# A change to a kernel

A Trainium2 kernel in raw Bass. Each change is traced through the code before it is run; then its result is given, and at the end why.

## The inputs

From the reference program:

~~~python
D_MODEL = 1024
BATCH = 1
SEQ = 256
DEPTH = 2
HEAD_DIM = 64
N_SB_HEADS = 8
N_MOBA_HEADS = 8
N_ATT_HEADS = N_SB_HEADS + N_MOBA_HEADS
ATT_W = N_ATT_HEADS * HEAD_DIM
SB_QBLOCK = 128
MOBA_BLOCK = 256
MOBA_TOPK = 3
MOBA_QBLOCK = 32
N_RET_HEADS = 4
RET_DK = D_MODEL // N_RET_HEADS
RET_DV = 2 * RET_DK
RET_QK_W = N_RET_HEADS * RET_DK
RET_V_W = N_RET_HEADS * RET_DV
RET_CHUNK = 128
D_FF = -(-8 * D_MODEL // 768) * 256
ROPE_THETA = 10000.0
NORM_EPS = 1e-6
GN_EPS = 1e-5
NEG = -1e30
N_EVEN = (DEPTH + 1) // 2
N_ODD = DEPTH // 2
CONV_WIDTH = 512
CONV_GROUPS = 8
CONV_K = 3
MLA_HEADS = 8
MLA_Q_LORA = 256
MLA_KV_LORA = 128
MLA_NOPE = 64
MLA_ROPE = 32
MLA_V = 64
MLA_QK = MLA_NOPE + MLA_ROPE
DIL_PATTERNS = ((128, 1), (512, 4), (2048, 16))
DIL_GROUPS = len(DIL_PATTERNS)
DIL_HEADS = 8
DIL_HEAD_DIM = 64
DIL_WIDTH = DIL_HEADS * DIL_HEAD_DIM
N_BRANCH = 3
Q_BLOCK = 128
EPS = 1e-6
SPLIT_POINTS = tuple(int(v) for v in np.cumsum(SPLIT_SIZES)[:-1])
def setup_inputs(seed=0):
    out = dict(first_inputs(seed))
    for name, value in second_inputs(seed + 1).items():
        if name != "x":
            out[name + "_2"] = value
    return out
def setup_inputs(seed=0):
    import zlib
    import numpy as np
    out = dict(_drawn_inputs(seed))
    spreads = {}
    factors = {'norm_g_2': 2.719,
     'b_gate_2': 2.784,
     'conv_b_2': 6.39,
     'q_a_norm_g_2': 8.0,
     'kv_a_norm_g_2': 8.0,
     'mla_q_norm_g_2': 8.0,
     'mla_k_norm_g_2': 8.0,
     'dil_q_norm_g_2': 8.0,
     'dil_k_norm_g_2': 8.0}
    for name, (base, spread) in spreads.items():
        noise = np.random.default_rng([zlib.crc32(name.encode()), seed]).standard_normal(out[name].shape)
        drawn = base * np.exp(spread * noise) if base else spread * noise
        out[name] = jnp.asarray(drawn.astype(out[name].dtype))
    for name, factor in factors.items():
        out[name] = (out[name] * factor).astype(out[name].dtype)
    return out
~~~

## The kernel

This version passes the check below. Parts that the changes do not touch are left out, as marked.

~~~python
from contextlib import ExitStack
import numpy as np
import concourse.bass as bass
from concourse import mybir
D = 1024
T = 256
P = 128
KT = D // P
HD = 64
D_FF = 2816
FT = D_FF // P
EPS = 1e-6
# ... lines 13 to 15 left out
B_QKV = 0
# ... lines 17 to 19 left out
B_RET = B_DOWN0 + FT
# ... lines 21 to 23 left out
B_HYB = B_DOWN1 + FT
HYB_BLOCKS = 88 + 12 + 8
N_BLOCKS = B_HYB + LAYERS2 * HYB_BLOCKS
G_QKV = 0
# ... lines 28 to 30 left out
G_RET = G_DOWN0 + 8
# ... lines 32 to 34 left out
G_HYB = G_DOWN1 + 8
HYB_TILES = 88 + 24 + 8
# ... lines 37 to 49 left out
L_DQ = L_KVA + 1
L_DK = L_DQ + 3
LC = L_DK + 3
N_COLS = C_HYB + LAYERS2 * LC
H_BZ, H_DQ, H_DV, H_CZ, H_A = 4, 8, 32, 44, 48
H_MERGE = 64
H_WO = 100
DIL = (1, 4, 16)
# ... lines 58 to 69 stand in the diff
    BESIDE[0 if _n < 3 else _n - 2 if _n < 18 else 16].append(H_CZ + _n)
TAKEN = [BESIDE[0][:1], BESIDE[0][1:]] + BESIDE[1:17]
# ... lines 72 to 80 left out
class Ring:
    def __init__(self, slots, base=0):
        self.slots, self.base, self.n = slots, base, 0
    def next(self):
        n = self.n
        self.n += 1
        freed = self.base + (n - self.slots + 1 if n >= self.slots else 0)
        return n % self.slots, freed, self.base + n + 1
class Chain:
    def __init__(self, eng, sem):
        self.eng, self.sem, self.n = eng, sem, 0
# ... lines 92 to 95 left out
    def wait(self, n=None):
# ... lines 97 to 103 left out
def build(nc, a, out):
# ... lines 105 to 111 left out
    with ctx:
        def sb(name, shape, dt=fp32, stack=ctx):
            return stack.enter_context(nc.sbuf_tensor(name, shape, dt))
        def sem(name):
            return ctx.enter_context(nc.semaphore(name))
# ... lines 117 to 123 left out
        whi = sb("whi", [P, 4, 1024], f32r)
        wlo = sb("wlo", [P, 4, 1024], f32r)
        rstd = sb("rstd", [P, T])
        cols = sb("cols", [P, N_COLS])
        lcol = sb("lcol", [P, LC])
        nq = sb("nq", [P, 3])
        mod = sb("mod", [P, 96])
        modA = sb("modA", [P, 8])
        ident = sb("ident", [P, P])
# ... lines 133 to 135 left out
        G = ctx.enter_context(nc.psum_tensor("G", [P, 2, 512], fp32))
        S = ctx.enter_context(nc.psum_tensor("S", [P, 3, 512], fp32))
        Tp = ctx.enter_context(nc.psum_tensor("Tp", [P, 2, 512], fp32))
# ... lines 139 to 144 left out
        att = ExitStack()
        sqk = sb("sqk", [P, 8, T], stack=att)
# ... lines 147 to 153 stand in the diff
        pr = sb("pr", [P, 2, 384], stack=att)
        pt = sb("pt", [P, 2, 384], stack=att)
# ... lines 156 to 167 stand in the diff
        adrow = sb("adrow", [P, 2, 512], stack=start)
        start.close()
# ... lines 170 to 172 left out
        af = sb("af", [P, 2, T], stack=ffn)
        ffn.close()
# ... lines 175 to 181 stand in the diff
        rsin = sb("rsin", [P, T], stack=ret)
        dec = sb("dec", [P, 4, T], stack=ret)
        rmu = sb("rmu", [P, T], stack=ret)
        yr = sb("yr", [P, 16, 2 * T], f32r, stack=ret)
# ... lines 186 to 193 left out
        dqk = sb("dqk", [P, 24, T], stack=second)
        dv = sb("dv", [P, 2, 1536], stack=second)
        qkT = sb("qkT", [96, 8, 2 * T], stack=second)
# ... lines 197 to 208 left out
        at = sb("at", [P, 4, T], stack=second)
# ... lines 210 to 237 left out
        qks = sb("qks", [P, 2, 2, 8 * 96], stack=sq2)
        sq2.close()
# ... lines 240 to 245 stand in the diff
        ss_done = sem("ss_done")
        ln_done = sem("ln_done")
# ... lines 248 to 251 left out
        s_done, s_free = sem("s_done"), sem("s_free")
        t_done, t_free = sem("t_done"), sem("t_free")
# ... lines 254 to 256 left out
        in_x, in_cols, in_const, in_att = sem("in_x"), sem("in_cols"), sem("in_const"), sem("in_att")
# ... lines 258 to 261 left out
        rows_done, rows_copied = sem("rows_done"), sem("rows_copied")
# ... lines 263 to 273 left out
        d_sq, d_rs, d_norm = sem("d_sq"), sem("d_rs"), sem("d_norm")
# ... lines 275 to 285 left out
        def gslot(g):
            return G[:, g % 2, 0:T]
# ... lines 288 to 291 left out
        def taken(g, r4=0):
            return g // 4 + 1 + r4
# ... lines 294 to 317 left out
        def _(pool):
# ... lines 319 to 329 left out
            with pool.Fori(0, LAYERS2) as l:
                for j in range(24):
                    head, grp = j // 3, j % 3
# ... lines 333 to 338 left out
        def _(pe):
            def run(b, g, n_out, k_of, moving, b4=0, g4=0, each_k=None, half=None):
                t = 0
                for m in range(n_out):
                    if g + m >= 2:
                        pe.wait_ge(slot_free[(g + m - 2) % 4], taken(g + m - 2) + g4)
                    o = gslot(g + m)
                    for k in range(k_of):
                        c = t % 8
                        slot = (b + t // 8) % 4
                        if c == 0:
                            pe.wait_ge(w_lo, b + t // 8 + 1 + 4 * b4)
# ... lines 351 to 353 left out
                        wh, wl = whi[:, slot, c * P:(c + 1) * P], wlo[:, slot, c * P:(c + 1) * P]
# ... lines 355 to 358 left out
                        if t % 8 == 0:
                            ins.then_inc(blk_done, 1)
# ... lines 361 to 366 stand in the diff
                    pe.wait_ge(slot_free[(g + n - 2) % 4], taken(g + n - 2) + g4)
                pe.wait_ge(w_lo, b + 2 + 4 * b4)
                for k in range(KT):
# ... lines 370 to 375 left out
                for n in range(2):
# ... lines 377 to 381 left out
                    ins.then_inc(blk_done, 1)
            def run_first(half):
                for k in range(4 * half, 4 * half + 4):
                    pe.wait_ge(hi_ready, k + 1)
                    pe.wait_ge(h_ready, k + 1)
                    for n in range(4):
# ... lines 388 to 390 left out
                        wh, wl = whi[:, n, k * P:(k + 1) * P], wlo[:, n, k * P:(k + 1) * P]
# ... lines 392 to 429 left out
            s_ring, t_ring, o_ring = Ring(3), Ring(2), Ring(1)
            def use_s():
                slot, freed, _ = s_ring.next()
                if not (isinstance(freed, int) and freed == 0):
                    pe.wait_ge(s_free, freed)
                return slot
            def use_t():
                slot, freed, _ = t_ring.next()
                if not (isinstance(freed, int) and freed == 0):
                    pe.wait_ge(t_free, freed)
                return slot
            def pv_head(odd, parts, ready, bank=None):
                to = O if bank is None else bank
                if not odd and bank is None:
                    _, freed, _ = o_ring.next()
                    if not (isinstance(freed, int) and freed == 0):
                        pe.wait_ge(o_free, freed)
                pe.wait_ge(*ready)
                o = 64 * odd
                for n, (v0, v1, p_) in enumerate(parts):
                    pe.matmul(to[o:o + 64, 0:T], v0, p_[:, 0:T], start=(n == 0), stop=False)
                    ins = pe.matmul(to[o:o + 64, P:T], v1, p_[:, T:384], start=False,
# ... lines 452 to 462 stand in the diff
                    ins = pe.transpose(Tp[:, slot, j * P:(j + 1) * P], src[:, j * P:(j + 1) * P], ident[:, :])
                ins.then_inc(t_done, 1)
# ... lines 465 to 474 left out
            def sb_scores(hh):
                g = 13 + 2 * (hh // 2)
                pe.wait_ge(slot_free[g % 4], taken(g))
                slot = use_s()
                t, o = hh // 2, 64 * (hh % 2)
                kk, qq = sqk[o:o + 64, 4 + t, :], sqk[o:o + 64, t, :]
                pe.matmul(S[:, slot, 0:T], kk[:, 0:P], qq, start=True, stop=True)
                pe.matmul(S[:, slot, T:384], kk[:, P:T], qq[:, P:T], start=True, stop=True).then_inc(s_done, 1)
            def sb_sums(hh):
                slot = use_s()
                pe.wait_ge(sb_sp, hh // 4 + 1)
# ... lines 486 to 518 stand in the diff
                    transposes_p(pr[:, (i - 1) % 2, :])
# ... lines 520 to 544 stand in the diff
            sum_of_squares(1)
            def ffn(b, g, n):
# ... lines 547 to 555 left out
            def ret_scores(hh):
# ... lines 557 to 560 left out
                for o, r in ((0, slice(0, T)), (T, slice(P, T))):
                    for half in range(2):
                        kk = rqk[:, 8 + 2 * hh + half, P if o else 0:T if o else P]
                        q = rqk[:, 2 * hh + half, r]
                        ins = pe.matmul(S[:, 0, o:o + r.stop - r.start], kk, q, start=(half == 0), stop=(half == 1))
                ins.then_inc(r_sc, 1)
# ... lines 567 to 573 stand in the diff
                    o = S[:, 1 + m // 2, (m % 2) * T:(m % 2 + 1) * T]
                    c = 512 * hh + P * m
                    pe.matmul(o, rv[:, 0, c:c + P], rp[:, hh % 2, 0:T], start=True, stop=False)
                    ins = pe.matmul(o[:, P:T], rv[:, 1, c:c + P], rp[:, hh % 2, T:384], start=False, stop=True)
                ins.then_inc(r_o, 1)
            def ret_sum(src, sem_, n):
                slot = use_t()
                pe.wait_ge(sem_, n)
                for m in range(4):
                    ins = pe.matmul(Tp[:, slot, 0:T], ones[:, :], sq[:, src + m, :], start=(m == 0), stop=(m == 3))
                ins.then_inc(t_done, 1)
# ... lines 585 to 596 stand in the diff
                            ret_scores(hh)
                        elif part == 1:
# ... lines 599 to 609 left out
            with pe.Fori(0, LAYERS2) as l:
                b4, g4 = l * (HYB_BLOCKS // 4), l * (HYB_TILES // 4)
                s_ring = Ring(3, L1_S + l * HYB_S)
                t_ring = Ring(2, L1_T + l * HYB_T)
                o_ring = Ring(1, L1_O + l * HYB_O)
                t_base = L1_T + l * HYB_T
                def use_s():
                    slot, freed, _ = s_ring.next()
                    pe.wait_ge(s_free, freed)
                    return slot
                def use_t():
                    slot, freed, _ = t_ring.next()
                    pe.wait_ge(t_free, freed)
                    return slot
                def to_keys(src, n):
                    slot = use_t()
                    for j in range(n):
                        ins = pe.transpose(Tp[:, slot, j * P:(j + 1) * P], src[:, j * P:(j + 1) * P], ident[:, :])
                    ins.then_inc(t_done, 1)
                def block1(j):
                    run(B_HYB + j, G_HYB + j, 1, 8, of_h, b4=b4, g4=g4)
# ... lines 631 to 666 left out
                def mla_transposes(hh):
# ... lines 668 to 673 left out
                    ins.then_inc(t_done, 1)
                def d_sums(j):
                    slot = use_t()
                    pe.wait_ge(d_sq, l * 24 + j + 1)
                    pe.matmul(Tp[:, slot, 0:T], bones[:, :], sq[:, j % 8, :], start=True, stop=True).then_inc(t_done, 1)
                pe.wait_ge(in_hyb, 64)
                for j in range(24):
# ... lines 681 to 683 left out
                    if j == 2:
                        mla_projections()
# ... lines 686 to 707 stand in the diff
                    last = 2 * p + 1
                    n = last + 1 if last < 8 else 8 + 3 * (last - 7)
                    pe.wait_ge(t_free, t_base + (HYB_T - 32 + n))
                    n_grp = 1 if last < 8 else 3
                    for grp in range(n_grp):
                        for kt, q0, c in ((0, 0, slice(0, T)), (1, P, slice(T, 384))):
                            for e in range(2):
                                i = 2 * p + e
                                v = vm[:, kt, 64 * i:64 * i + 64] if i < 8 else \
                                    dv[:, kt, 512 * grp + 64 * (i - 8):512 * grp + 64 * (i - 7)]
                                ins = pe.matmul(O[64 * e:64 * e + 64, q0:T], v, pt2[:, e, grp, c],
                                                start=(grp == 0 and kt == 0), stop=(grp == n_grp - 1 and kt == 1))
# ... lines 720 to 734 stand in the diff
                        block1(j)
                    if i >= 1:
# ... lines 737 to 753 left out
        def _(act):
            chain = Chain(act, act_own)
            def hi(n, r4=0):
                s = n % 4
                act.wait_ge(w_raw[s], 16 * (n // 4 + 1) + 16 * r4)
                if n >= 4:
                    act.wait_ge(blk_done, n - 3 + 4 * r4)
                act.activation(whi[:, s, :], raw[:, s, :], ACT.Copy).then_inc(w_hi, 1)
            def square_x(k):
                act.activation(sq[:, k, :], x[:, k, :], ACT.Square).then_inc(sq_ready, 1)
            def root(n):
                act.wait_ge(ss_done, n + 1)
                act.activation(rstd[:, :], S[:, 2, 0:T], ACT.Ln, bias=EPS, scale=1.0 / D).then_inc(ln_done, 1)
                act.wait_ge(ln_done, n + 1)
                act.activation(rstd[:, :], rstd[:, :], ACT.Exp, scale=-0.5).then_inc(rstd_ready, 1)
# ... lines 769 to 776 left out
            t_ring = Ring(2)
            def evac_t(dst, n=384, scale=1.0):
# ... lines 779 to 788 stand in the diff
            act.wait_ge(silu_col, 1)
            act.activation(silcb[:, :, :], silc[:, 8:16].unsqueeze(2).broadcast_to([P, 8, 32]), ACT.Copy,
                           scale=1.0 / 32).then_inc(silu_c, 1)
            act.preload_act_table_set(LNEXP)
            act.wait_ge(in_x, 16)
            for dst, name in ((ident, "ident"), (cmask, "cmask"), (slopes, "slopes")):
                act.dma_start(dst[:, :], a[name]).then_inc(in_const, 16)
            for dst, name in ((usum, "usum"), (sbm, "sbm"), (mcos, "mcos"), (msin, "msin")):
                act.dma_start(dst[:, :], a[name]).then_inc(in_att, 16)
# ... lines 798 to 800 left out
            for half in range(2):
                for vec in range(2):
# ... lines 803 to 805 left out
                    act.activation(adrow[:, vec, :], Tp[:, vec, :], ACT.Copy).then_inc(rows_copied, 1)
# ... lines 807 to 823 left out
            def o_split(p):
                act.wait_ge(o_done, p + 1)
                act.activation(oh[:, (p + 4) % 8, 0:T], att_out(p), ACT.Copy).then_inc(o_hi, 1)
            def moba_exps(i):
                act.wait_ge(s_free, ATT_S.index(f"m{i}") + 1)
                for qt, r in ((0, slice(0, P)), (1, slice(P, 384))):
                    ins = act.activation(pr[:, i % 2, r], pr[:, i % 2, r], ACT.Exp, scale=-1.0,
# ... lines 831 to 852 stand in the diff
                    qkv_tile(b - 1)
                if 12 <= b < 20:
# ... lines 855 to 857 left out
                if b == 23:
# ... lines 859 to 865 stand in the diff
                o_split(p)
            def x_squares(b, n_blocks, g, ends, last=False):
                for bb in range(n_blocks):
                    if bb == 2:
                        act.preload_act_table_set(LNEXP)
                    for m in range(8):
                        if ends[m] == bb:
                            if m < 7 and not last:
                                hi(b + bb + 4)
                            act.wait_ge(slot_free[(g + m) % 4], taken(g + m))
# ... lines 876 to 904 left out
            def ret_part(hh, part):
                if part == 1:
# ... lines 907 to 911 left out
                    act.activation(sq[:, 0:4, :], S[:, 1:3, :].rearrange("p b (m t) -> p (b m) t", m=2),
                                   ACT.Copy).then_inc(r_of, 1)
# ... lines 914 to 917 left out
                elif part == 3:
                    slot, _, done = t_ring.next()
                    act.preload_act_table_set(LNEXP)
                    act.wait_ge(t_done, done)
                    act.activation(rstd[:, :], Tp[:, slot, 0:T], ACT.Ln, bias=GN_EPS, scale=1.0 / 512).then_inc(t_free, 1)
                    act.wait_ge(t_free, done)
                    act.activation(rstd[:, :], rstd[:, :], ACT.Exp, scale=-0.5).then_inc(r_norm, 1)
                    act.wait_ge(r_y, hh + 1)
# ... lines 926 to 942 stand in the diff
            x_squares(B_RET_O, 16, G_RET_O, two_each)
# ... lines 944 to 949 left out
            with act.Fori(0, LAYERS2) as l:
                chain.restart()
                b4, g4 = l * (HYB_BLOCKS // 4), l * (HYB_TILES // 4)
                t_ring = Ring(2, L1_T + l * HYB_T)
                s_base = L1_S + l * HYB_S
                def wait_t():
                    slot, _, done = t_ring.next()
                    act.wait_ge(t_done, done)
                    return slot
# ... lines 959 to 961 left out
                def done(j):
                    act.wait_ge(blk_done, B_HYB + j + 1 + 4 * b4)
                def freed(ins, j):
                    ins.then_inc(slot_free[(G_HYB + j) % 4], 1)
# ... lines 966 to 1002 left out
                def d_root(j):
                    slot = wait_t()
                    if j >= 2:
                        act.wait_ge(d_norm, l * 24 + j - 1)
                    act.activation(at[:, j % 2, :], Tp[:, slot, 0:T], ACT.Ln, bias=EPS, scale=1.0 / HD).then_inc(t_free, 1)
                    act.wait_ge(t_free, L1_T + l * HYB_T + t_ring.n)
                    act.activation(at[:, j % 2, :], at[:, j % 2, :], ACT.Exp, scale=-0.5).then_inc(d_rs, 1)
                for j in range(24):
                    done(H_DQ + j)
                    act.activation(sq[:, j % 8, :], gslot(G_HYB + H_DQ + j), ACT.Square).then_inc(d_sq, 1)
# ... lines 1013 to 1019 left out
                    if j == 6:
                        act.wait_ge(qk_ss, l + 1)
                        chain.link(act.activation(s32[:, :], s32[:, :], ACT.Ln, bias=EPS, scale=1.0 / 96))
                        act.activation(s32[:, :], s32[:, :], ACT.Exp, scale=-0.5).then_inc(qk_rs, 1)
# ... lines 1024 to 1044 stand in the diff
                    if i < 8:
                        act.wait_ge(s_free, s_base + score_uses(i))
# ... lines 1047 to 1055 left out
                def y_split(idx, ready, src):
                    act.wait_ge(*ready)
                    act.activation(yh[:, idx, 0:T], src, ACT.Copy).then_inc(y_hi, 1)
                def head_block(j):
                    done(j)
                    t, kind = (j - H_A) // 4, (j - H_A) % 4
                    if j < H_A:
                        act.activation(cz[:, j - H_CZ, :], gslot(G_HYB + j), ACT.Tanh, scale=0.5).then_inc(tanh_ready, 1)
# ... lines 1064 to 1105 left out
        def _(dve):
# ... lines 1107 to 1191 left out
            def minus_sums(hh):
                slot = wait_s()
                dve.tensor_tensor(zs[:, hh, :], zs[:, hh, :], S[:, slot, 0:384], ALU.subtract).then_inc(s_free, 1)
            def o_split(p):
                dve.wait_ge(o_hi, p + 1)
                o = (p + 4) % 8
# ... lines 1198 to 1203 stand in the diff
                                                   accum_out=mn[:, i % 2, qt:qt + 1])
                ins.then_inc(s_free, 1)
# ... lines 1206 to 1289 left out
            def rope_ret(n):
                A, B = rqk[:, 8 * n:8 * n + 8:2, :], rqk[:, 8 * n + 1:8 * n + 8:2, :]
                cos, sin = bc(rcos[:, :], 4), bc(rsin[:, :], 4)
                for g in range(G_RET + 8 * n + 4, G_RET + 8 * n + 8):
                    dve.wait_ge(slot_free[g % 4], taken(g))
# ... lines 1295 to 1301 left out
            def ret_part(hh, part):
                if part == 0:
                    dve.wait_ge(r_sc, hh + 1)
# ... lines 1305 to 1311 stand in the diff
                    for m in range(4):
                        c = C_RETGN + 4 * hh + m
                        ins = dve.scalar_tensor_tensor(out=sq[:, m, :], in0=sq[:, m, :], scalar=cols[:, c:c + 1],
                                                       in1=rstd[:, :], op0=ALU.mult, op1=ALU.mult)
                    chain.link(ins)
                    dve.tensor_tensor(sq[:, 0:4, :], sq[:, 0:4, :], rg[:, 4 * hh:4 * hh + 4, :], ALU.mult).then_inc(r_y, 1)
# ... lines 1318 to 1340 left out
            with dve.Fori(0, LAYERS2) as l:
                chain.restart()
                b4, g4 = l * (HYB_BLOCKS // 4), l * (HYB_TILES // 4)
# ... lines 1344 to 1347 left out
                def done(j):
                    dve.wait_ge(blk_done, B_HYB + j + 1 + 4 * b4)
                def freed(ins, n):
                    ins.then_inc(slot_free[(G_HYB + n) % 4], 1)
                def wait_s():
                    slot, _, d_ = s_ring.next()
# ... lines 1354 to 1411 left out
                def mla_rope(n):
# ... lines 1413 to 1425 left out
                        ins.then_inc(qk_ready, 1)
                    else:
# ... lines 1428 to 1435 stand in the diff
                    next_lo(H_DQ + j)
                    if j >= 2:
# ... lines 1438 to 1591 left out
        return (np.arange(T, dtype=f)[:, None] * inv[None, :]).astype(f)
# ... lines 1593 to 1603 left out
def blocks(w, cols=None, tiles=None):
    if cols is not None:
        w = w[:, cols]
# ... lines 1607 to 1612 stand in the diff
    halves = lambda base: np.concatenate([base + 64 * hh + 32 * half + np.arange(32)
# ... lines 1614 to 1633 stand in the diff
        o = np.stack([blocks(i[f"w_out_{b}_2"][l], tiles=True) for b in "abc"])
        for mm in range(4):
            for r in range(3):
                pairs = [(q % 3, 2 * mm + q // 3) for q in (2 * r, 2 * r + 1)]
# ... lines 1638 to 1643 left out
    first = i["ada_w"][0][:, 0:2 * D].reshape(4, 2, P, 2, 2, 512)[:, :, :, ::-1]
    ada[0:16] = first.transpose(4, 3, 0, 2, 1, 5).reshape(16, P, D)
    cols = [columns(i["norm_gains"]), columns(i["final_norm"]), columns(i["ret_gn"]), columns(i["ada_b"])]
# ... lines 1647 to 1653 stand in the diff
        "w": w, "ada": ada, "cols": np.concatenate(cols, axis=1), "c": columns(i["c"]), "crow": i["c"].reshape(1, D),
        "x": i["x"][0].T.reshape(KT, P, T).transpose(1, 0, 2),
# ... lines 1656 to 1672 left out
~~~

## The check

Each version is built for the chip and then run in the instruction-level simulator with its race detector on. The run must end, and the outputs must be finite and agree with the reference within bounds. A version can fail by a data race, a semaphore race, a deadlock, NaN or inf, wrong values, a read of memory that it has not written, or a refusal by the build. The simulator fills memory that was never written with NaN and refuses most reads of bytes that still belong to an earlier tile.

## Change 1, to the kernel above

~~~diff
--- before.py
+++ after.py
@@ -58,12 +58,12 @@
 N_BACK = (128, 128, 128)
 SLOPES = [2.0 ** (-8.0 * (n + 1) / 24) for n in range(24)]
 HYB_S = 4 + 4 + 8 + 24
-HYB_T = 2 + 1 + 24 + 12 + 8 + 8 + 24
+HYB_T = 2 + 1 + 24 + 8 + 8 + 24
 HYB_O = 8
 ATT_S = ["m0", "m1", "m2", "m3", "z0", "z1", "m4", "m5", "z2", "z3", "m6", "m7", "z4", "z5", "z6", "z7",
          "c0", "c1", "c2", "c3", "c4", "c5", "c6", "c7"]
 L1_S = len(ATT_S)
-L1_T = 8 + 8 + 16 + 8
+L1_T = 8 + 8
 L1_O = 8
 BESIDE = [[] for _ in range(18)]
 for _n in range(H_MERGE - H_CZ):
@@ -147,7 +147,6 @@
         mqk = sb("mqk", [P, 8, T], stack=att)
         mro = sb("mro", [P, 8, T], stack=att)
         rtmp = sb("rtmp", [P, 2, T], stack=att)
-        vT = sb("vT", [P, 4, T], stack=att)
         vtok = sb("vtok", [P, 2, 1024], stack=att)
         zs = sb("zs", [P, 8, 384], stack=att)
         sp = sb("sp", [P, 8, 384], stack=att)
@@ -156,12 +155,12 @@
         mn = sb("mn", [P, 2, 2], stack=att)
         rs = sb("rs", [P, 2, 2], stack=att)
         ri = sb("ri", [P, 2, 2], stack=att)
+        sb("gap_oh", [P, 40], stack=att)
+        oh = sb("oh", [P, KT, 2 * T], f32r, stack=att)
         usum = sb("usum", [P, P], stack=att)
         sbm = sb("sbm", [P, 384], stack=att)
         mcos = sb("mcos", [P, T], stack=att)
         msin = sb("msin", [P, T], stack=att)
-        sb("gap_oh", [P, 40], stack=att)
-        oh = sb("oh", [P, KT, 2 * T], f32r, stack=att)
         att.close()
         start = ExitStack()
         adaw = sb("adaw", [P, 16, 1024], stack=start)
@@ -175,7 +174,6 @@
         ret = ExitStack()
         rqk = sb("rqk", [P, 16, T], stack=ret)
         rv = sb("rv", [P, 2, 2048], stack=ret)
-        rvT = sb("rvT", [P, 2, T], stack=ret)
         rg = sb("rg", [P, 16, T], stack=ret)
         rp = sb("rp", [P, 2, 384], stack=ret)
         rcos = sb("rcos", [P, T], stack=ret)
@@ -240,6 +238,7 @@
         w_raw = [sem(f"w_raw{i}") for i in range(4)]
         w_hi, w_lo = sem("w_hi"), sem("w_lo")
         blk_done = sem("blk_done")
+        tok_done = sem("tok_done")
         slot_free = [sem(f"slot_free{i}") for i in range(4)]
         sq_ready = sem("sq_ready")
         sq_summed = sem("sq_summed")
@@ -361,6 +360,26 @@
                         elif half is not None and k == k_of - 1:
                             ins.then_inc(half, 1)
                 assert t % 8 == 0
+            def run_tokens(b, g, j, b4=0, g4=0):
+                for jj, tt in {0: ((0, 0), (0, 1)), 1: ((1, 0), (1, 1)), 2: ((2, 0),), 3: ((3, 0), (2, 1), (3, 1))}[j]:
+                    slot = (b + jj) % 4
+                    o = G[:, (g + tt) % 2, :]
+                    if jj == 0:
+                        pe.wait_ge(slot_free[(g + tt - 2) % 4], taken(g + tt - 2) + g4)
+                        pe.wait_ge(slot_free[(g + tt) % 4], taken(g + tt - 4) + g4)
+                    if tt == 0:
+                        pe.wait_ge(w_lo, b + jj + 1 + 4 * b4)
+                    for kk in range(2):
+                        k = 2 * jj + kk
+                        hh, hl = h[:, k, tt * P:(tt + 1) * P], h[:, k, T + tt * P:T + (tt + 1) * P]
+                        wh, wl = whi[:, slot, kk * 512:(kk + 1) * 512], wlo[:, slot, kk * 512:(kk + 1) * 512]
+                        pe.matmul(o, hh, wh, start=(k == 0), stop=False)
+                        pe.matmul(o, hl, wh, start=False, stop=False)
+                        ins = pe.matmul(o, hh, wl, start=False, stop=(k == KT - 1))
+                    if tt == 1:
+                        ins.then_inc(blk_done, 1)
+                    elif jj == 3:
+                        ins.then_inc(tok_done, 1)
             def run_two(b, g, base, b4=0, g4=0):
                 o = [gslot(g), gslot(g + 1)]
                 for n in range(2):
@@ -452,11 +471,6 @@
                                     stop=(n == len(parts) - 1))
                 if odd:
                     ins.then_inc(o_done, 1)
-            def transposes_v(src):
-                slot = use_t()
-                for j in range(2):
-                    ins = pe.transpose(Tp[:, slot, j * P:(j + 1) * P], src[:, j * P:(j + 1) * P], ident[:, :])
-                ins.then_inc(t_done, 1)
             def transposes_p(src):
                 slot = use_t()
                 for j in range(3):
@@ -486,33 +500,31 @@
                 pe.matmul(S[:, slot, T:384], usum[:, :], sp[:, hh, T:384], start=True, stop=True)
                 pe.matmul(S[:, slot, 0:T], usum[:, :], sp[:, hh, 0:T], start=True, stop=False)
                 pe.matmul(S[:, slot, P:T], ones[:, :], sp[:, hh, T:384], start=False, stop=True).then_inc(s_done, 1)
-            def v_of_att(t):
-                g = 8 + t if t < 4 else 16 + t
-                pe.wait_ge(slot_free[g % 4], taken(g))
-                transposes_v(vT[:, t % 4, :])
             def sb_pair(p):
-                pe.wait_ge(t_free, 12 + p + 1)
-                if p:
+                if p == 0:
+                    for g in range(20, 24):
+                        pe.wait_ge(slot_free[g % 4], taken(g))
+                else:
                     pe.wait_ge(s_free, L1_S)
                 for hh in (2 * p, 2 * p + 1):
                     c = 64 * hh
                     pv_head(hh % 2, [(vtok[:, 0, c:c + 64], vtok[:, 1, c:c + 64], zs[:, hh, :])], (sb_a, hh + 1),
                             S[:, p - 1, :] if p else None)
-            def moba_scores(i):
-                slot = use_s()
-                g, o = i // 4, 32 * (i % 4)
-                q = [mro[o:o + 32, 2 * half + g, :] for half in range(2)]
-                kk = [mro[o:o + 32, 4 + 2 * half + g, :] for half in range(2)]
-                for half in range(2):
-                    pe.matmul(S[:, slot, 0:P], q[half][:, 0:P], kk[half][:, 0:P], start=(half == 0), stop=(half == 1))
-                for half in range(2):
-                    ins = pe.matmul(S[:, slot, P:384], q[half][:, P:T], kk[half], start=(half == 0), stop=(half == 1))
-                ins.then_inc(s_done, 1)
+            def moba_scores(i0):
+                slots = [use_s(), use_s()]
+                for c0, c1, q0, k1 in ((0, P, 0, P), (P, 384, P, T)):
+                    for half in range(2):
+                        for e in range(2):
+                            g, o = (i0 + e) // 4, 32 * ((i0 + e) % 4)
+                            q, kk = mro[o:o + 32, 2 * half + g, q0:q0 + P], mro[o:o + 32, 4 + 2 * half + g, 0:k1]
+                            ins = pe.matmul(S[:, slots[e], c0:c1], q, kk, start=(half == 0), stop=(half == 1))
+                            if c0 and half:
+                                ins.then_inc(s_done, 1)
             for b in range(24):
                 i = b - 12
                 if i == 0:
                     pe.wait_ge(rope_ready, 2)
-                if 0 <= i < 8:
+                if i in (0, 2, 4, 6):
                     moba_scores(i)
                 if 1 <= i <= 8:
                     pe.wait_ge(pn_ready, i)
@@ -520,25 +532,23 @@
                 if b in (15, 17, 19, 21):
                     sb_scores(b - 15)
                     sb_scores(b - 14)
-                if b >= 4:
+                if b // 4 in (2, 5):
+                    run_tokens(B_QKV + b // 4 * 4, G_QKV + b // 4 * 4, b % 4)
+                elif b >= 4:
                     run(B_QKV + b, G_QKV + b, 1, 8, of_h)
+                if i == 1:
+                    for g in range(8, 12):
+                        pe.wait_ge(slot_free[g % 4], taken(g))
                 if 1 <= i <= 8:
                     j, col = i - 1, 512 + 64 * (i - 1)
                     pv_head(j % 2, [(vtok[:, 0, col:col + 64], vtok[:, 1, col:col + 64], pt[:, j % 2, :])],
-                            (t_free, 4 + j + 1))
-                if 9 <= b <= 12:
-                    v_of_att(b - 9)
-                if 21 <= b:
-                    v_of_att(b - 17)
+                            (t_free, j + 1))
                 if b == 14:
                     pe.wait_ge(in_att, 64)
-                if b == 23:
-                    sb_pair(0)
                 if b in (21, 23):
                     for hh in range(2 * b - 42, 2 * b - 38):
                         sb_sums(hh)
-            v_of_att(7)
-            for p in range(1, 4):
+            for p in range(4):
                 sb_pair(p)
             run(B_ATT_O, G_ATT_O, 8, 8, lambda m, k: oh[:, k, :],
                 each_k=lambda k: pe.wait_ge(o_free, 5 + k % 4))
@@ -567,7 +577,8 @@
             def ret_out(hh):
                 pe.wait_ge(r_pt, hh + 1)
                 if hh == 0:
-                    pe.wait_ge(t_free, 32)
+                    for g in range(G_RET + 28, G_RET + 32):
+                        pe.wait_ge(slot_free[g % 4], taken(g))
                 else:
                     pe.wait_ge(r_of, hh)
                 for m in range(4):
@@ -585,12 +596,10 @@
             for b in range(48):
                 if b == 0:
                     run_two(B_RET, G_RET, 16)
+                elif b // 16 == 1:
+                    run_tokens(B_RET + b // 4 * 4, G_RET + b // 4 * 4, b % 4)
                 elif b > 1:
                     run(B_RET + b, G_RET + b, 1, 8, of_h)
-                if 17 <= b < 33:
-                    g = G_RET + b - 1
-                    pe.wait_ge(slot_free[g % 4], taken(g))
-                    transposes_v(rvT[:, (b - 17) % 2, :])
                 if b in RET_PARTS:
                     for hh, part in RET_PARTS[b]:
                         if part == 0:
@@ -686,22 +695,24 @@
                     if j >= 16:
                         mla_transposes(j - 16)
                 for j in range(12):
-                    block1(H_DV + j)
+                    run_tokens(B_HYB + H_DV + j // 4 * 4, G_HYB + H_DV + j // 4 * 4, j % 4, b4, g4)
                     if j == 0:
                         d_sums(23)
-                    else:
-                        g = G_HYB + H_DV + j - 1
-                        pe.wait_ge(slot_free[g % 4], taken(g) + g4)
-                        to_keys(at[:, (j - 1) % 4, :], 2)
-                def scores2(i, grp):
+                def mla_scores(i):
                     slot = use_s()
-                    if i < 8:
-                        q, kk = qkT[:, i, 0:T], qkT[:, i, T:2 * T]
-                    else:
-                        o, t = 64 * (i % 2), (i - 8) // 2
-                        q, kk = dqk[o:o + 64, 4 * grp + t, :], dqk[o:o + 64, 12 + 4 * grp + t, :]
+                    q, kk = qkT[:, i, 0:T], qkT[:, i, T:2 * T]
                     pe.matmul(S[:, slot, 0:P], q[:, 0:P], kk[:, 0:P], start=True, stop=True)
                     pe.matmul(S[:, slot, P:384], q[:, P:T], kk, start=True, stop=True).then_inc(s_done, 1)
+                def dil_scores(head):
+                    p, e = head // 2, head % 2
+                    for units in (((3 * p + 2 * e, 0), (3 * p + 2 * e, 64)), ((3 * p + 1, 64 * e),)):
+                        slots = [use_s() for _ in units]
+                        for c0, c1, q0, k1 in ((0, P, 0, P), (P, 384, P, T)):
+                            for slot, (t, o) in zip(slots, units):
+                                ins = pe.matmul(S[:, slot, c0:c1], dqk[o:o + 64, t, q0:q0 + P], dqk[o:o + 64, 12 + t, 0:k1],
+                                                start=True, stop=True)
+                                if c0:
+                                    ins.then_inc(s_done, 1)
                 def pair_outs(p):
                     _, freed, _ = o_ring.next()
                     pe.wait_ge(o_free, freed)
@@ -720,15 +731,15 @@
                     ins.then_inc(o_done, 1)
                 for i in range(17):
                     if i == 0:
-                        g = G_HYB + H_CZ - 1
-                        pe.wait_ge(slot_free[g % 4], taken(g) + g4)
-                        to_keys(at[:, 3, :], 2)
                         block1(BESIDE[0][0])
+                        for g in range(G_HYB + H_CZ - 4, G_HYB + H_CZ):
+                            pe.wait_ge(slot_free[g % 4], taken(g) + g4)
                         pe.wait_ge(t_free, t_base + (HYB_T - 32))
                         pe.wait_ge(d_norm, l * 24 + 24)
-                    if i < 16:
-                        for grp in range(1 if i < 8 else 3):
-                            scores2(i, grp)
+                    if i < 8:
+                        mla_scores(i)
+                    elif i < 16:
+                        dil_scores(i - 8)
                     if i >= 3 and i % 2:
                         pair_outs((i - 3) // 2)
                     for j in BESIDE[i][1 if i == 0 else 0:]:
@@ -779,10 +790,11 @@
                 slot, _, done = t_ring.next()
                 act.wait_ge(t_done, done)
                 act.activation(dst, Tp[:, slot, 0:n], ACT.Copy, scale=scale).then_inc(t_free, 1)
-            def evac_v(dst):
-                slot, _, done = t_ring.next()
-                act.wait_ge(t_done, done)
-                act.activation(dst, Tp[:, slot, 0:T].rearrange("p (j c) -> p j c", j=2), ACT.Copy).then_inc(t_free, 1)
+            def evac_tokens(g, dst, tt):
+                for half in range(2):
+                    n = 2 * half + tt
+                    act.activation(dst[:, tt, half * T:half * T + T], G[:, (g + n) % 2, half * T:half * T + T],
+                                   ACT.Copy).then_inc(slot_free[(g + n) % 4], 1)
             act.wait_ge(in_c, 32)
             act.activation(silc[:, 8:16], silc[:, 0:8], ACT.Silu).then_inc(silu_col, 1)
             act.activation(cs[:, :], cs[:, :], ACT.Silu)
@@ -831,22 +843,26 @@
                                          bias=mn[:, i % 2, qt:qt + 1], accum_out=rs[:, i % 2, qt:qt + 1])
                 ins.then_inc(p_ready, 1)
             def qkv_tile(b):
+                tokens = vtok[:, :, 512:1024] if b < 12 else vtok[:, :, 0:512]
+                if b in (10, 22):
+                    act.wait_ge(tok_done, b // 12 + 1)
+                    evac_tokens(G_QKV + b - 2, tokens, 0)
                 act.wait_ge(blk_done, b + 1)
+                if b // 4 in (2, 5):
+                    if b % 4 == 3:
+                        evac_tokens(G_QKV + b - 3, tokens, 1)
+                    hi(b + 4)
+                    return
                 if b < 8:
                     dst, scale = mqk[:, b, :], -HD ** -0.5 if b < 4 else 1.0
-                elif 12 <= b < 20:
+                else:
                     dst, scale = sqk[:, (b - 12) // 2 + 4 * (b % 2), :], 1.0 if b % 2 else HD ** -0.5
-                else:
-                    dst, scale = vT[:, b % 4, :], 1.0
                 act.activation(dst, first_tile(b) if b < 4 else gslot(b), ACT.Copy, scale=scale)\
                    .then_inc(slot_free[b % 4], 1)
                 hi(b + 4)
             for b in range(25):
                 if b in (15, 17, 19, 21):
                     o_split((b - 15) // 2)
-                if 10 <= b <= 13 or b >= 22:
-                    c = P * (b - 6 if b <= 13 else b - 22)
-                    evac_v(vtok[:, :, c:c + P])
                 if 13 <= b <= 20:
                     evac_t(pt[:, (b - 13) % 2, :])
                 if b >= 1:
@@ -859,7 +875,6 @@
                     for hh in range(4):
                         sb_weights(hh)
             o_split(4)
-            evac_v(vtok[:, :, 3 * P:4 * P])
             for hh in range(4, 8):
                 sb_weights(hh)
             for p in range(5, 8):
@@ -926,17 +941,19 @@
                     act.activation(yr[:, 4 * hh:4 * hh + 4, 0:T], sq[:, 0:4, :], ACT.Copy).then_inc(r_hi, 1)
             for b in range(48):
                 g = G_RET + b
+                if b // 16 == 1 and b % 4 == 2:
+                    act.wait_ge(tok_done, 2 + b // 4 - 3)
+                    evac_tokens(g - 2, rv[:, :, (b - 18) * P:(b - 14) * P], 0)
                 act.wait_ge(blk_done, B_RET + b + 1)
                 if b < 16:
-                    dst, f, scale = rqk[:, b, :], ACT.Copy, 1.0 if b < 8 else 256 ** -0.5
+                    act.activation(rqk[:, b, :], gslot(g), ACT.Copy, scale=1.0 if b < 8 else 256 ** -0.5)\
+                       .then_inc(slot_free[g % 4], 1)
                 elif b < 32:
-                    dst, f, scale = rvT[:, b % 2, :], ACT.Copy, 1.0
+                    if b % 4 == 3:
+                        evac_tokens(g - 3, rv[:, :, (b - 19) * P:(b - 15) * P], 1)
                 else:
-                    dst, f, scale = rg[:, b - 32, :], ACT.Silu, 1.0
-                act.activation(dst, gslot(g), f, scale=scale).then_inc(slot_free[g % 4], 1)
+                    act.activation(rg[:, b - 32, :], gslot(g), ACT.Silu).then_inc(slot_free[g % 4], 1)
                 hi(B_RET + b + 4)
-                if 17 <= b < 33:
-                    evac_v(rv[:, :, (b - 17) * P:(b - 16) * P])
                 for hh, part in RET_PARTS.get(b, ()):
                     ret_part(hh, part)
             ret_part(3, 3)
@@ -1024,21 +1041,16 @@
                     if j >= 16:
                         slot = wait_t()
                         act.activation(qkT[:, j - 16, :], Tp[0:96, slot, :], ACT.Copy).then_inc(t_free, 1)
-                def evac_dv(t):
-                    slot = wait_t()
-                    act.activation(dv[:, :, t * P:(t + 1) * P], Tp[:, slot, 0:T].rearrange("p (j c) -> p j c", j=2),
-                                   ACT.Copy).then_inc(t_free, 1)
                 for j in range(12):
+                    if j % 4 == 2:
+                        act.wait_ge(tok_done, l * 3 + (6 + j // 4 + 1))
+                        evac_tokens(G_HYB + H_DV + j - 2, dv[:, :, (j - 2) * P:(j + 2) * P], 0)
                     done(H_DV + j)
-                    if j < 2:
-                        act.wait_ge(d_norm, l * 24 + 23 + j)
-                    freed(act.activation(at[:, j % 4, :], gslot(G_HYB + H_DV + j), ACT.Copy), H_DV + j)
+                    if j % 4 == 3:
+                        evac_tokens(G_HYB + H_DV + j - 3, dv[:, :, (j - 3) * P:(j + 1) * P], 1)
                     next_hi(H_DV + j)
                     if j == 0:
                         d_root(23)
-                    else:
-                        evac_dv(j - 1)
-                evac_dv(11)
                 act.preload_act_table_set("exp_and_others")
                 def exps(i):
                     s = i % 2
@@ -1198,6 +1210,8 @@
                 dve.tensor_tensor(oh[:, o, T:2 * T], att_out(p), oh[:, o, 0:T], ALU.subtract).then_inc(o_free, 1)
             def moba_minima(i):
                 slot = wait_s()
+                if i >= 2:
+                    dve.wait_ge(t_done, 0 + i - 1)
                 for qt, r in ((0, slice(0, P)), (1, slice(P, 384))):
                     ins = dve.tensor_tensor_reduce(out=pr[:, i % 2, r], in0=S[:, slot, r], in1=cmask[:, r], scale=1.0,
                                                    scalar=3e38, op0=ALU.add, op1=ALU.min,
@@ -1305,7 +1319,7 @@
                     dve.tensor_tensor(rp[:, hh % 2, 0:T], S[:, 0, 0:T], dec[:, hh, :], ALU.mult)
                     dve.tensor_tensor(rp[:, hh % 2, T:384], S[:, 0, T:384], dec[:, hh, 0:P], ALU.mult).then_inc(r_pt, 1)
                 elif part == 2:
-                    dve.wait_ge(t_free, 32 + 2 * hh + 1)
+                    dve.wait_ge(t_free, 8 + 2 * hh + 1)
                     dve.tensor_tensor(sq[:, 0:4, :], sq[:, 0:4, :], bc(rmu[:, :], 4), ALU.subtract).then_inc(r_c, 1)
                 elif part == 3:
                     dve.wait_ge(r_norm, hh + 1)
@@ -1428,8 +1442,8 @@
                         chain.link(ins)
                 def d_norm_tile(j):
                     dve.wait_ge(d_rs, l * 24 + j + 1)
-                    grp = (j % 12) // 4
-                    gain = nq[:, grp:grp + 1] if j < 12 else lcol[:, L_DK + grp:L_DK + grp + 1]
+                    kind = j % 3
+                    gain = nq[:, kind:kind + 1] if j < 12 else lcol[:, L_DK + kind:L_DK + kind + 1]
                     dve.scalar_tensor_tensor(out=dqk[:, j, :], in0=dqk[:, j, :], scalar=gain, in1=at[:, j % 2, :],
                                              op0=ALU.mult, op1=ALU.mult).then_inc(d_norm, 1)
                 for j in range(24):
@@ -1607,6 +1621,11 @@
     k, n = w.shape
     v = w.reshape(k // P, P, n // P, P).transpose(2, 0, 1, 3)
     return v if tiles else v.reshape(-1, 8, P, P)
+def token_blocks(w, cols=None):
+    if cols is not None:
+        w = w[:, cols]
+    v = w.reshape(4, 2, P, w.shape[1] // 512, 4, P).transpose(3, 0, 1, 4, 2, 5)
+    return v.reshape(-1, 8, P, P)
 def columns(v):
     return np.ascontiguousarray(np.asarray(v).reshape(-1, P).T)
 def lay_out(i):
@@ -1614,20 +1633,24 @@
                                           for g in range(2) for half in range(2) for hh in range(4 * g, 4 * g + 4)])
     s, m = np.arange(512), 512
     pairs = np.stack([s.reshape(4, P), 1024 + s.reshape(4, P)], axis=1).reshape(-1)
-    qkv_cols = np.concatenate([halves(m), halves(1024 + m), 2048 + m + s, pairs, 2048 + s])
-    parts = [blocks(i["att_w_qkv"][0], qkv_cols), blocks(i["att_w_o"][0])]
+    qkv = i["att_w_qkv"][0]
+    parts = [blocks(qkv, np.concatenate([halves(m), halves(1024 + m)])), token_blocks(qkv, 2048 + m + s),
+             blocks(qkv, pairs), token_blocks(qkv, 2048 + s), blocks(i["att_w_o"][0])]
     def gate_up(w):
         v = w.reshape(D, 2, FT, P).transpose(0, 2, 1, 3).reshape(D, 2 * D_FF)
         return blocks(v)
     parts += [gate_up(i["ffn_w_gate_up"][0]), blocks(i["ffn_w_down"][0])]
-    parts += [blocks(i["ret_w_in"][0]), blocks(i["ret_w_o"][0])]
+    ret = i["ret_w_in"][0]
+    parts += [blocks(ret[:, 0:2048]), token_blocks(ret[:, 2048:4096]), blocks(ret[:, 4096:]), blocks(i["ret_w_o"][0])]
     parts += [gate_up(i["ffn_w_gate_up"][1]), blocks(i["ffn_w_down"][1])]
+    units = [(2 * p + e, g) for p in range(4) for e, g in ((0, 0), (0, 1), (0, 2), (1, 2), (1, 0), (1, 1))]
+    by_tile = np.concatenate([512 * g + HD * head + np.arange(HD) for head, g in units])
     for l in range(LAYERS2):
         w = i["w_in_2"][l]
         at = np.cumsum([0] + [512] * 4 + [256, 128, 32, 512] + [1536] * 3 + [512, 3072])
         a_b, a_c, a_x, a_z, c_q, c_kv, k_pe, b_z, dq, dk, dv, c_z, gate = (w[:, p:q] for p, q in zip(at[:-1], at[1:]))
         parts += [blocks(c_q), blocks(c_kv), blocks(np.pad(k_pe, ((0, 0), (0, 96))))]
-        parts += [blocks(v) for v in (b_z, dq, dk, dv, c_z)]
+        parts += [blocks(b_z), blocks(dq, by_tile), blocks(dk, by_tile), token_blocks(dv), blocks(c_z)]
         conv = np.stack([v.reshape(D, 4, P) for v in (a_c, a_x, a_b, a_z)], axis=2).reshape(D, 2048)
         parts += [blocks(conv)]
         g = blocks(gate, tiles=True).reshape(3, 8, 8, P, P)
@@ -1647,7 +1670,7 @@
     for l in range(LAYERS2):
         cols += [columns(i["norm_g_2"][l]), columns(i["b_gate_2"][l]), columns(i["conv_w_2"][l]),
                  columns(i["conv_b_2"][l]), columns(i["q_a_norm_g_2"][l]), columns(i["kv_a_norm_g_2"][l]),
-                 columns(np.tile(i["dil_q_norm_g_2"][l], (1, 2))), columns(np.tile(i["dil_k_norm_g_2"][l], (1, 2)))]
+                 columns(i["dil_q_norm_g_2"][l][[0, 1, 2, 2, 0, 1]]), columns(i["dil_k_norm_g_2"][l][[0, 1, 2, 2, 0, 1]])]
     rows = np.stack([i["mla_q_norm_g_2"], i["mla_k_norm_g_2"]], axis=1)
     kv = i["w_ukv_2"].reshape(LAYERS2, P, 8, 2, 64).transpose(0, 1, 3, 2, 4).reshape(LAYERS2, P, 1024)
     return {
~~~

### Trace

1. The diff, in order.
 - Constants: HYB_T loses 12, L1_T becomes 16.
 - SBUF: vT and rvT go, and gap_oh/oh move ahead of usum, sbm, mcos, msin.
 - New semaphore tok_done, and PE `run_tokens` on G banks, whi/wlo and slot_free.
 - `transposes_v`/`v_of_att` go; `sb_pair` waits change.
 - `moba_scores` takes two heads, on S.
 - PE QKV, RET and HYB loops use run_tokens. `scores2` becomes `mla_scores`/`dil_scores`.
 - ACT: `evac_tokens` into vtok, rv, dv; at waits removed.
 - DVE: a t_done wait in moba_minima, new t_free constant, gain index.
 - Host: `token_blocks`, `by_tile`, gain columns.

2. T-ring counts. Attention keeps 8 transposes_p, and retention has 8 ret_sum (two per head, as `8 + 2 * hh + 1` implies). L1_T = 16 agrees. Per layer, HYB_T - 32 = 2+1+24+8 = 35 uses precede the probabilities, and the removed 12 are exactly the dv transposes. The PV wait `(t_free, j + 1)` covers evac_t number j, since no V evacuation comes first.

3. SBUF. Before the old usum: 8+8+8+2+4+8+12+12+3+3 = 68 KiB plus 48 bytes. start holds adaw 64 KiB plus adrow 4 KiB = 68 KiB. Do the early DMAs into usum..msin now hit adaw or adrow? Without vT they would begin at 64 KiB, but the moved gap (160 bytes) and oh (16 KiB) put usum past 80 KiB. oh overlaps adrow, but is first written by o_split at b=15, after products of h. In ret, rcos moves from 53 to 51 KiB and dec to 53..57 KiB. Both lie in the sp range, 46..58 KiB, as before (50..62 KiB). The ffn sizes and the DMA waits for these are left out. Growth is negative.

4. run_tokens weights. token_blocks yields [group, jj, kk, c4, P, P], so tile kk*4+c4 of block jj holds rows (2*jj+kk)*128 and columns c4*128. The slice `kk * 512:(kk + 1) * 512` reads just that, with k = 2*jj+kk. Output is h.T @ w, [128 tokens, 512 columns], 2 KiB: one bank. The three products hi·hi, lo·hi and hi·lo are kept. start only at k=0 per bank and stop at k=7, so each bank has one open group.

5. Progress counts by hand, b=8..11. j=0 runs (0,0),(0,1), blk_done 9. j=1 gives 10. j=2 runs (2,0) with no increment. j=3 runs (3,0) with tok_done 1, (2,1) with blk_done 11, (3,1) with blk_done 12. Can slot 10%4 be overwritten before (2,1)? hi(14) waits blk_done 11, which sits on (2,1). Can it deadlock? (3,0) needs w_lo 12; hi(11) was issued in qkv_tile(7), before any wait on tok_done. ACT at tile 10 waits tok_done 1, evacuates bank 0, then waits blk_done 11. PE reaches both unaided.

6. G-bank hand-over. evac_tokens with tt=0 increments slots g and g+2; tt=1 does g+1 and g+3. Tile g+4 waits for g+2, the second half of bank 0; its first half is earlier on ACT, whose queue the Trainium skill (ScalarE) calls strict FIFO. Entry to a group waits g-2 and g-4 for bank 0, g-1 and g-3 for bank 1. While ACT reads bank 0, PE writes only bank 1. The Trainium skill's PSUM page makes collisions per bank and quadrant, so none arises here.

7. Does the stricter entry wait lock up? At b=20 PE needs tile 19, freed by ACT qkv_tile(19) at its b=20, after evac_t needing t_done 8. PE issues transposes(7) before run_tokens, so that is met. In HYB, j=0 needs dk tile 23 freed before d_sums(23). ACT's square of tile 23 needs only its block; the freeing line for dqk is left out, but d_norm_tile works in place on dqk, so the raw copy must precede normalisation.

8. tok_done. Attention makes 2, retention 4, each layer 3. ACT waits 1, 2; then `2 + b // 4 - 3` = 3 at b=18, 6 at b=30; then l*3+7, +8, +9. Only PE increments, in order.

9. Readers of the token values. Moba PV at i=1 waits tiles 8..11; sb_pair(0) waits 20..23; ret_out(0) waits G_RET+28..31, whose ACT evacuations follow the earlier groups; HYB waits the last four before any pair_outs. Destination columns: b=10 fills 512:1024 of vtok, b=22 fills 0:512; rv at b=18 and 19 takes 0:512; dv at j=10 and 11 takes 1024:1536.

10. Paired moba scores. Ring order m0 m1 m2 m3 z0 z1 m4 m5 z2 z3 m6 m7 equals ATT_S. Different row groups now go to different S banks, as the Trainium skill demands. s_done comes once per head, in order. Is pr overwritten too early? scores(3) is issued at b=14 before transposes(1), so the old implicit order is gone. The new DVE wait for i=3 is t_done 2, transposes 0 and 1, the last reader of pr[1]. For i=7 it is 6, which includes transposes(5). That closes it.

11. Earlier ring demand: m5 at b=16 needs freed 5, z0 from b=15; m7 at b=18 needs freed 9, z2 from b=17. minima(3) and minima(5) wait t_done 2 and 4, issued by b=14 and b=16. At b=16 PE needs no more than z0, so transposes(3) is not behind minima(5). The DVE loop body is left out, so its exact interleave is not shown.

12. Dilated units: tile 3p holds (e0,g0),(e0,g1); 3p+1 holds (e0,g2),(e1,g2); 3p+2 holds (e1,g0),(e1,g1). dil_scores emits g0, g1 from tile 3p+2e and g2 from row 64e of 3p+1, matching pair_outs' grp order. Gains [0,1,2,2,0,1] make columns g0|g1, g2|g2, g0|g1, picked by j%3; 12 is a multiple of 3, so the keys agree too. Two slots out of three are taken at once, both in different banks.

13. The removed ACT waits on d_norm 23 and 24 guarded at, which dv no longer uses; d_root(23) keeps d_norm 22. PE keeps its wait on d_norm 24 before scores.

14. Weighing: every replaced wait has a counterpart, and the counts agree. The riskiest new access is the overwrite of pr by moba_minima for a head scored early; `dve.wait_ge(t_done, 0 + i - 1)` closes it. Left-out DVE and ffn lines leave a modest risk of a hang or overlap. The forecast is a pass.

Verdict before the run: it passes the check (chance of passing: 82 in 100).

### Result

The version passed the check. It also gave the right result on a Trainium2 chip.

## Why change 1 passed

A near version failed with a data race:

~~~text
RaceCondition: Single-core race (core 0)
WRITE(adrow) without proper synchronization with prior op WRITE(usum) that updates in_att to 16, but this WRITE only waited on in_att >= 0. The prior op is SDMA packets on HWDGE queue of Activation (qActDynamicHW) engines 0,1,2,3,4,5,6,7,8,9,10,11,12,13,14,15 (#3 on engine 0).
Prior Instruction I-8586 : ACT DMACopy out=[dt.float32@usum_set:[[128, 128], [1, 128]]] in=[dt.float32@in_usum_set:[[128, 128], [1, 128]]] queue=qActDynamicHW mode=Copy oob_is_err=True cce_op=AluOpType.bypass single_packet=False ant_dge_precooked=True  update:S[in_att]+=16
[cut]
~~~

From that version to this one:

~~~diff
--- before.py
+++ after.py
@@ -156,10 +156,10 @@
         rs = sb("rs", [P, 2, 2], stack=att)
         ri = sb("ri", [P, 2, 2], stack=att)
+        sb("gap_oh", [P, 40], stack=att)
+        oh = sb("oh", [P, KT, 2 * T], f32r, stack=att)
         usum = sb("usum", [P, P], stack=att)
         sbm = sb("sbm", [P, 384], stack=att)
         mcos = sb("mcos", [P, T], stack=att)
         msin = sb("msin", [P, T], stack=att)
-        sb("gap_oh", [P, 40], stack=att)
-        oh = sb("oh", [P, KT, 2 * T], f32r, stack=att)
         att.close()
         start = ExitStack()
~~~

The near version broke in the SBUF layout. In attention, the buffers before `usum` now sum to 8+8+8+2+8+12+12+3+3 = 64 KiB plus 48 bytes, because the 4 KiB `vT` is gone. The `start` stack holds `adaw` (64 KiB) and then `adrow` (64 to 68 KiB). Taking both stacks from one base, which the message bears out, the old `usum` began just past `adrow`.

In the near version, with `oh` still last, `usum`, `sbm`, `mcos` and `msin` occupy about 64 to 68 KiB, inside `adrow` but for the last few bytes. ACT issues their DMAs with `.then_inc(in_att, 16)` and later runs `act.activation(adrow[:, vec, :], Tp[:, vec, :], ACT.Copy)` without waiting on `in_att`; the printed wait is PE's `pe.wait_ge(in_att, 64)`. The message names exactly WRITE(adrow) after WRITE(usum), with only `in_att >= 0` waited on.

Declaring `gap_oh` and `oh = sb("oh", [P, KT, 2 * T], f32r, stack=att)` first puts `usum` past 80 KiB. Now `oh` overlaps `adrow`, but the printed first writer is `o_split`, at ACT's b = 15.

The rule comes from the message: a write must wait for the DMA that writes the same bytes. The Trainium skill's DMA page likewise makes the completion semaphore the ordering available.

The trace in hindsight. The forecast was right. Step 3 decided it: it asked whether the early DMAs would hit `adaw` or `adrow`, found that they would begin at 64 KiB without `vT`, and closed it with the moved `oh`, the same pair that the near version's message names. Step 14 instead ranked the `pr` overwrite as riskiest; that wait is real, but no run shown removes it.



Steps 3, 7 and 11 rested partly on left-out lines: the ffn sizes, the line that frees the `dqk` tiles, and the DVE loop body. The pass settles their doubts about races and hangs for this version in the simulator; the chip result is a separate run, and it was right.

To carry over. When a buffer is removed from a stack that shares its bytes with another stack, recompute the offset of every later buffer that an early DMA fills, and check that writers of the overlaid buffers wait for that DMA.
